# A change to a kernel

A Trainium2 kernel in Tile. Each change is traced through the code before it is run; then its result is given, and at the end why.

## The inputs

From the reference program:

~~~python
D_MODEL = 1024
BATCH = 1
SEQ = 2048
DEPTH = 1
D_MIX = D_MODEL
D_A = D_MIX // 2
D_B = D_MIX - D_A
CHUNK = 128
H_A = 4
HD_A = D_A // H_A
H_B = 4
HD_B = D_B // H_B
CONV_W = 31
D_FF = 4 * D_MODEL
IN_COLS = 2 * D_A + 2 * D_B
EPS = 1e-6
kernel_name = "hybrid_sgu_conformer_conv_block"
_drawn_inputs = setup_inputs
def setup_inputs(seed: int = 0) -> dict:
    key = jax.random.key(seed)
    ks = jax.random.split(key, 20)
    f32 = jnp.float32
    nrm = lambda k, shape, scale: jax.random.normal(k, shape, f32) * scale
    return {
        "x": jax.random.normal(ks[0], (BATCH, SEQ, D_MODEL), f32),
        "norm1_g": 1.0 + nrm(ks[1], (DEPTH, D_MODEL), 0.05),
        "w_in": nrm(ks[2], (DEPTH, D_MODEL, IN_COLS), D_MODEL ** -0.5),
        "sgu_ln_g": 1.0 + nrm(ks[3], (DEPTH, D_A), 0.05),
        "sgu_ln_b": nrm(ks[4], (DEPTH, D_A), 0.02),
        "sgu_w": nrm(ks[5], (DEPTH, H_A, CHUNK, CHUNK), CHUNK ** -0.5),
        "sgu_b": 1.0 + nrm(ks[6], (DEPTH, H_A, CHUNK), 0.1),
        "conv_w": nrm(ks[7], (DEPTH, CONV_W, D_B), CONV_W ** -0.5),
        "conv_b": nrm(ks[8], (DEPTH, D_B), 0.02),
        "conv_ln_g": 1.0 + nrm(ks[9], (DEPTH, D_B), 0.05),
        "conv_ln_b": nrm(ks[10], (DEPTH, D_B), 0.02),
        "w_out": nrm(ks[11], (DEPTH, D_MIX, D_MODEL), D_MIX ** -0.5),
        "norm2_g": 1.0 + nrm(ks[12], (DEPTH, D_MODEL), 0.05),
        "w_ff1": nrm(ks[13], (DEPTH, D_MODEL, D_FF), D_MODEL ** -0.5),
        "w_ff2": nrm(ks[14], (DEPTH, D_FF, D_MODEL), D_FF ** -0.5),
        "final_g": 1.0 + nrm(ks[15], (D_MODEL,), 0.05),
    }
def setup_inputs(seed=0):
    import zlib
    import numpy as np
    out = dict(_drawn_inputs(seed))
    spreads = {}
    factors = {'sgu_ln_g': 4.247,
     'sgu_ln_b': 24.792,
     'conv_b': 4.045,
     'conv_ln_b': 7.055,
     'conv_ln_g': 3.636,
     'sgu_b': 2.922}
    for name, (base, spread) in spreads.items():
        noise = np.random.default_rng([zlib.crc32(name.encode()), seed]).standard_normal(out[name].shape)
        drawn = base * np.exp(spread * noise) if base else spread * noise
        out[name] = __import__('jax').numpy.asarray(drawn.astype(out[name].dtype))
    for name, factor in factors.items():
        out[name] = (out[name] * factor).astype(out[name].dtype)
    return out
~~~

## The kernel

This version passes the check below.

~~~python
from contextlib import ExitStack
import concourse.bass as bass
import concourse.tile as tile
from concourse import mybir
from concourse.masks import make_identity
from concourse._compat import with_exitstack
F32 = mybir.dt.float32
F32R = mybir.dt.float32r
BF16 = mybir.dt.bfloat16
AF = mybir.ActivationFunctionType
ALU = mybir.AluOpType
P = 128
D = 1024
S = 2048
NB = 4
TB = 512
KD = D // P
NF = 32
TAPS = 31
HALO = TAPS - 1
EPS = 1e-6
V_G1, V_G2, V_LNG, V_LNB, V_CB, V_CG, V_CBE = 0, 8, 16, 20, 24, 28, 32
V_CW = 36
NV = V_CW + 4 * TAPS
@with_exitstack
def hybrid_block_kernel(
    ctx: ExitStack,
    tc: tile.TileContext,
    x: bass.AP,
    xt: bass.AP,
    w_ct: bass.AP,
    w_v: bass.AP,
    w_o: bass.AP,
    w_1: bass.AP,
    w_2: bass.AP,
    sgu_wt: bass.AP,
    sgu_b: bass.AP,
    vecs: bass.AP,
    final_g: bass.AP,
    out: bass.AP,
):
    nc = tc.nc
    const = ctx.enter_context(tc.tile_pool(name="const", bufs=1))
    main = ctx.enter_context(tc.tile_pool(name="main", bufs=31))
    t2 = ctx.enter_context(tc.tile_pool(name="t2", bufs=12))
    resid = ctx.enter_context(tc.tile_pool(name="resid", bufs=8))
    gpool = ctx.enter_context(tc.tile_pool(name="gpool", bufs=6))
    small = ctx.enter_context(tc.tile_pool(name="small", bufs=4))
    ps_mm = ctx.enter_context(tc.tile_pool(name="ps_mm", bufs=4, space=bass.MemoryType.PSUM))
    ps_cv = ctx.enter_context(tc.tile_pool(name="ps_cv", bufs=2, space=bass.MemoryType.PSUM))
    ps_tp = ctx.enter_context(tc.tile_pool(name="ps_tp", bufs=2, space=bass.MemoryType.PSUM))
    def big(name, dtype=F32):
        return main.tile([P, 1024], dtype, tag="big", name=name)
    def tmp(name, dtype=F32):
        return t2.tile([P, 512], dtype, tag="tmp", name=name)
    def mm_tile(name):
        return ps_mm.tile([P, 512], F32, tag="mm", name=name)
    def tp_tile(name):
        return ps_tp.tile([P, 512], F32, tag="tp", name=name)
    def split(src, hi, lo):
        nc.scalar.copy(hi, src)
        nc.gpsimd.tensor_tensor(lo, src, hi.bitcast(F32), op=ALU.subtract)
    def load_split(ap, name):
        raw = big(f"{name}_raw")
        nc.sync.dma_start(raw, ap)
        hi = big(f"{name}_hi", F32R)
        lo = big(f"{name}_lo", F32R)
        split(raw, hi, lo)
        return hi, lo
    def mm3(ps, terms):
        n = len(terms)
        for i, ((lh, ll), (rh, rl)) in enumerate(terms):
            nc.tensor.matmul(ps, lh, rh, start=(i == 0), stop=False)
            nc.tensor.matmul(ps, lh, rl, start=False, stop=False)
            nc.tensor.matmul(ps, ll, rh, start=False, stop=(i == n - 1))
    def pair(hl, sl):
        return hl[0][:, sl], hl[1][:, sl]
    ident = const.tile([P, P], F32, name="ident")
    make_identity(nc, ident)
    ones = const.tile([P, P], F32, name="ones")
    nc.vector.memset(ones, 1.0)
    nhalf = const.tile([P, 4], F32, name="nhalf")
    nc.vector.memset(nhalf, -0.5)
    vec = const.tile([P, NV], F32, name="vec")
    nc.sync.dma_start(vec, vecs)
    def v(off, j):
        return vec[:, off + j:off + j + 1]
    r1 = const.tile([P, 16], F32, name="r1")
    def rsqrt(dst, src, mul):
        ve = small.tile([P, 4], F32, tag="ve", name="ve")
        n = dst.shape[1]
        nc.vector.tensor_scalar(ve[:, :n], src, mul, EPS, op0=ALU.mult, op1=ALU.add)
        nc.gpsimd.tensor_tensor(dst, ve[:, :n], nhalf[:, :n], op=ALU.pow)
    def sumsq(dst, src):
        junk = t2.tile([P, 1024], BF16, tag="tmp", name="junk")
        nc.scalar.activation(junk, src, AF.Square, accum_out=dst)
    def norm1_stats(b):
        ss = small.tile([P, 4], F32, tag="ss", name="ss1")
        for i in range(4):
            xin = big("xin")
            nc.sync.dma_start(xin, x[(4 * b + i) * P:(4 * b + i + 1) * P, :])
            sumsq(ss[:, i:i + 1], xin)
        rsqrt(r1[:, 4 * b:4 * b + 4], ss, 1.0 / D)
    def make_h(b):
        ps = tp_tile("rbc")
        for i in range(4):
            dg = small.tile([P, P], F32, tag="dg", name="dg")
            nc.vector.tensor_scalar_mul(dg, ident, r1[:, 4 * b + i:4 * b + i + 1])
            nc.tensor.matmul(ps[:, i * P:(i + 1) * P], ones, dg, start=True, stop=True)
        h = []
        for kp in range(4):
            xk = big("xt")
            nc.sync.dma_start(xk, xt[b, kp].rearrange("p a t -> p (a t)"))
            hi, lo = big("h_hi", F32R), big("h_lo", F32R)
            for a in range(2):
                sl = slice(a * 512, a * 512 + 512)
                hf = tmp("hf")
                nc.vector.scalar_tensor_tensor(
                    hf, xk[:, sl], v(V_G1, 2 * kp + a), ps, op0=ALU.mult, op1=ALU.mult)
                split(hf, hi[:, sl], lo[:, sl])
                h.append((hi[:, sl], lo[:, sl]))
        return h
    def proj_cols(h, col, name):
        w = load_split(w_ct[col].rearrange("p k c -> p (k c)"), f"w{col}")
        ps = mm_tile(name)
        mm3(ps, [(pair(w, slice(k * P, k * P + P)), h[k]) for k in range(KD)])
        return ps
    prev_g = [None] * 4
    def stage_g(b, h, mix):
        for j in range(4):
            pg = proj_cols(h, 12 + j, "pg")
            sg = tmp("sg")
            nc.scalar.activation(sg, pg, AF.Sigmoid)
            pv = proj_cols(h, 8 + j, "pv")
            g = gpool.tile([P, HALO + TB], F32, tag="g", name="g")
            if b == 0:
                nc.gpsimd.memset(g[:, :HALO], 0.0)
            else:
                nc.gpsimd.tensor_copy(g[:, :HALO], prev_g[j][:, TB:])
            nc.vector.tensor_tensor(g[:, HALO:], pv, sg, op=ALU.mult)
            prev_g[j] = g
            conv(b, j, g, mix)
    def conv(b, j, g, mix):
        acc = ps_cv.tile([P, 512], F32, tag="cv", name="acc")
        c = tmp("c")
        cw = V_CW + j * TAPS
        nc.vector.tensor_scalar(
            acc, g[:, 0:TB], vec[:, cw:cw + 1], v(V_CB, j), op0=ALU.mult, op1=ALU.add)
        for k in range(1, TAPS):
            nc.vector.scalar_tensor_tensor(
                c if k == TAPS - 1 else acc, g[:, k:k + TB], vec[:, cw + k:cw + k + 1], acc,
                op0=ALU.mult, op1=ALU.add)
        pt = tp_tile("ct")
        st = small.tile([P, 4, 6], F32, tag="st", name="st")
        mv = small.tile([P, 4, 2], F32, tag="mv", name="mv")
        rs = small.tile([P, 4], F32, tag="rs", name="rs")
        ch = tmp("ch")
        for i in range(4):
            nc.tensor.transpose(pt[:, i * P:(i + 1) * P], c[:, i * P:(i + 1) * P], ident)
        for i in range(4):
            nc.vector.bn_stats(st[:, i, :], pt[:, i * P:(i + 1) * P])
            nc.vector.bn_aggr(mv[:, i, :], st[:, i, :])
        rsqrt(rs, mv[:, :, 1], 1.0)
        for i in range(4):
            nc.vector.tensor_scalar(
                ch[:, i * P:(i + 1) * P], pt[:, i * P:(i + 1) * P], mv[:, i, 0:1], rs[:, i:i + 1],
                op0=ALU.subtract, op1=ALU.mult)
        pb = tp_tile("cb")
        for i in range(4):
            nc.tensor.transpose(pb[:, i * P:(i + 1) * P], ch[:, i * P:(i + 1) * P], ident)
        y = tmp("y")
        nc.scalar.activation(y, pb, AF.Silu, scale=v(V_CG, j), bias=v(V_CBE, j))
        split(y, *mix[4 + j])
    def stage_v(b, h, mix):
        wv = []
        for kp in range(4):
            w = load_split(w_v[kp].rearrange("p a c -> p (a c)"), "wv")
            wv += [pair(w, slice(0, 512)), pair(w, slice(512, 1024))]
        vh = []
        for i in range(4):
            ps = mm_tile("pvv")
            mm3(ps, [((h[k][0][:, i * P:(i + 1) * P], h[k][1][:, i * P:(i + 1) * P]), wv[k])
                     for k in range(KD)])
            gv = tmp("gv")
            nc.scalar.activation(gv, ps, AF.Gelu)
            st = small.tile([P, 6], F32, tag="vst", name="vst")
            mv = small.tile([P, 2], F32, tag="vmv", name="vmv")
            rs = small.tile([P, 1], F32, tag="vrs", name="vrs")
            nc.vector.bn_stats(st, gv)
            nc.vector.bn_aggr(mv, st)
            rsqrt(rs, mv[:, 1:2], 1.0)
            vn = tmp("vn")
            nc.vector.tensor_scalar(
                vn, gv, mv[:, 0:1], rs, op0=ALU.subtract, op1=ALU.mult)
            vh.append(vn)
        for j in range(4):
            pu = proj_cols(h, j, "pu")
            u = tmp("u")
            nc.scalar.activation(u, pu, AF.Gelu)
            pm = tp_tile("sgu")
            for i in range(4):
                nc.tensor.matmul(
                    pm[:, i * P:(i + 1) * P], vh[i][:, j * P:(j + 1) * P], wt[:, j, :],
                    start=True, stop=True)
            pm3 = pm.rearrange("p (c t) -> p c t", t=P)
            nc.vector.scalar_tensor_tensor(
                pm3, pm3, v(V_LNG, j), cbias[:, j:j + 1, :].to_broadcast([P, 4, P]),
                op0=ALU.mult, op1=ALU.add)
            a = tmp("a")
            nc.vector.tensor_tensor(a, pm, u, op=ALU.mult)
            split(a, *mix[j])
    def mix_tiles():
        m = []
        for _ in range(4):
            hi, lo = big("m_hi", F32R), big("m_lo", F32R)
            for a in range(2):
                sl = slice(a * 512, a * 512 + 512)
                m.append((hi[:, sl], lo[:, sl]))
        return m
    def stage_o(b, mix):
        x2 = []
        for i in range(4):
            t = resid.tile([P, D], F32, tag="x2", name="x2")
            nc.sync.dma_start(t, x[(4 * b + i) * P:(4 * b + i + 1) * P, :])
            x2.append(t)
        for dh in range(2):
            wo = []
            for kp in range(4):
                w = load_split(w_o[dh, kp].rearrange("p a c -> p (a c)"), "wo")
                wo += [pair(w, slice(0, 512)), pair(w, slice(512, 1024))]
            for i in range(4):
                ps = mm_tile("po")
                mm3(ps, [((mix[k][0][:, i * P:(i + 1) * P], mix[k][1][:, i * P:(i + 1) * P]), wo[k])
                         for k in range(KD)])
                xs = x2[i][:, dh * 512:dh * 512 + 512]
                nc.vector.tensor_tensor(xs, ps, xs, op=ALU.add)
        return x2
    def stage_h(x2):
        h2 = []
        for i in range(4):
            ss = small.tile([P, 1], F32, tag="ss2", name="ss2")
            r2 = small.tile([P, 1], F32, tag="r2", name="r2")
            sumsq(ss, x2[i])
            rsqrt(r2, ss, 1.0 / D)
            t = big("h2")
            nc.scalar.activation(t, x2[i], AF.Copy, scale=r2)
            h2.append(t)
        ht = []
        for kp in range(4):
            hi, lo = big("h2_hi", F32R), big("h2_lo", F32R)
            for a in range(2):
                k = 2 * kp + a
                sl = slice(a * 512, a * 512 + 512)
                ps = tp_tile("ht")
                for i in range(4):
                    nc.tensor.transpose(
                        ps[:, i * P:(i + 1) * P], h2[i][:, k * P:(k + 1) * P], ident)
                nc.scalar.activation(hi[:, sl], ps, AF.Copy, scale=v(V_G2, k))
                nc.vector.scalar_tensor_tensor(
                    lo[:, sl], ps, v(V_G2, k), hi[:, sl].bitcast(F32),
                    op0=ALU.mult, op1=ALU.subtract)
                ht.append((hi[:, sl], lo[:, sl]))
        return ht
    CH = 2
    def load_w1(c):
        return [load_split(w_1[c * CH + f].rearrange("p k c -> p (k c)"), "w1") for f in range(CH)]
    def load_w2(c):
        return [load_split(w_2[c * CH + f], "w2") for f in range(CH)]
    def stage_f(half, x2s, hts):
        nchunk = NF // CH
        w1 = load_w1(0)
        for c in range(nchunk):
            w2 = load_w2(c)
            ft = []
            for t in range(2):
                fhi, flo = big("f_hi", F32R), big("f_lo", F32R)
                fk = []
                for f in range(CH):
                    ps = mm_tile("pf")
                    mm3(ps, [(pair(w1[f], slice(k * P, k * P + P)), hts[t][k]) for k in range(KD)])
                    r = tmp("r")
                    nc.scalar.activation(r, ps, AF.Relu)
                    fq = tmp("fq")
                    nc.vector.scalar_tensor_tensor(fq, ps, 0.0, r, op0=ALU.max, op1=ALU.mult)
                    sl = slice(f * 512, f * 512 + 512)
                    split(fq, fhi[:, sl], flo[:, sl])
                    fk.append((fhi[:, sl], flo[:, sl]))
                ft.append(fk)
            if c + 1 < nchunk:
                w1 = load_w1(c + 1)
            for t in range(2):
                for i in range(4):
                    for dh in range(2):
                        ps = mm_tile("py")
                        ds = slice(dh * 512, dh * 512 + 512)
                        mm3(ps, [(pair(ft[t][f], slice(i * P, (i + 1) * P)), pair(w2[f], ds))
                                 for f in range(CH)])
                        xs = x2s[t][i][:, ds]
                        nc.vector.tensor_tensor(xs, ps, xs, op=ALU.add)
                    if c == nchunk - 1:
                        finish(2 * half + t, i, x2s[t][i])
    def finish(b, i, x3):
        ss = small.tile([P, 1], F32, tag="ss3", name="ss3")
        r3 = small.tile([P, 1], F32, tag="r3", name="r3")
        sumsq(ss, x3)
        rsqrt(r3, ss, 1.0 / D)
        o = big("o")
        nc.vector.scalar_tensor_tensor(o, x3, r3, fg, op0=ALU.mult, op1=ALU.mult)
        nc.sync.dma_start(out[(4 * b + i) * P:(4 * b + i + 1) * P, :], o)
    norm1_stats(0)
    hs = {0: make_h(0)}
    wt = const.tile([P, 4, P], F32, name="wt")
    nc.sync.dma_start(wt, sgu_wt.rearrange("h s t -> s h t"))
    nc.gpsimd.affine_select(
        out=wt, in_=wt, pattern=[[0, 4], [1, P]], compare_op=ALU.is_ge, fill=0.0,
        base=0, channel_multiplier=-1)
    cbias = const.tile([P, 4, P], F32, name="cbias")
    nc.sync.dma_start(cbias, sgu_b.unsqueeze(0).to_broadcast([P, 4, P]))
    for j in range(4):
        ps = tp_tile("rowsum")
        nc.tensor.matmul(ps[:, :P], ones, wt[:, j, :], start=True, stop=True)
        nc.vector.scalar_tensor_tensor(
            cbias[:, j, :], ps[:, :P], v(V_LNB, j), cbias[:, j, :], op0=ALU.mult, op1=ALU.add)
    fg = const.tile([P, D], F32, name="fg")
    nc.sync.dma_start(fg, final_g.unsqueeze(0).to_broadcast([P, D]))
    for half in range(2):
        b0, b1 = 2 * half, 2 * half + 1
        if half:
            norm1_stats(b0)
            hs[b0] = make_h(b0)
        mix0 = mix_tiles()
        stage_g(b0, hs[b0], mix0)
        stage_v(b0, hs[b0], mix0)
        norm1_stats(b1)
        hs[b1] = make_h(b1)
        mix1 = mix_tiles()
        stage_g(b1, hs[b1], mix1)
        xa = stage_o(b0, mix0)
        stage_v(b1, hs[b1], mix1)
        h2a = stage_h(xa)
        xb = stage_o(b1, mix1)
        h2b = stage_h(xb)
        stage_f(half, [xa, xb], [h2a, h2b])
_INS = ["x", "xt", "w_ct", "w_v", "w_o", "w_1", "w_2", "sgu_wt", "sgu_b", "vecs", "final_g"]
def kernel(x, norm1_g, w_in, sgu_ln_g, sgu_ln_b, sgu_w, sgu_b, conv_w, conv_b,
           conv_ln_g, conv_ln_b, w_out, norm2_g, w_ff1, w_ff2, final_g):
    import numpy as np
    import concourse.bacc as bacc
    from concourse.bass_utils import run_bass_kernel_spmd
    def c(a):
        return np.ascontiguousarray(a)
    xs = np.asarray(x)[0]
    wi, wo = np.asarray(w_in)[0], np.asarray(w_out)[0]
    w1, w2 = np.asarray(w_ff1)[0], np.asarray(w_ff2)[0]
    def cols(a):
        return np.asarray(a)[0].reshape(-1, P).T
    cw = np.asarray(conv_w)[0].reshape(TAPS, 4, P).transpose(2, 1, 0).reshape(P, 4 * TAPS)
    arrays = {
        "x": c(xs),
        "xt": c(xs.reshape(NB, TB, 4, 2, P).transpose(0, 2, 4, 3, 1)),
        "w_ct": c(wi.reshape(KD, P, 16, P).transpose(2, 1, 0, 3)),
        "w_v": c(wi[:, 512:1024].reshape(4, 2, P, 512).transpose(0, 2, 1, 3)),
        "w_o": c(wo.reshape(4, 2, P, 2, 512).transpose(3, 0, 2, 1, 4)),
        "w_1": c(w1.reshape(KD, P, NF, P).transpose(2, 1, 0, 3)),
        "w_2": c(w2.reshape(NF, P, D)),
        "sgu_wt": c(np.asarray(sgu_w)[0].transpose(0, 2, 1)),
        "sgu_b": c(np.asarray(sgu_b)[0]),
        "vecs": c(np.concatenate(
            [cols(a) for a in (norm1_g, norm2_g, sgu_ln_g, sgu_ln_b, conv_b, conv_ln_g, conv_ln_b)]
            + [cw], axis=1)),
        "final_g": c(final_g),
    }
    nc = bacc.Bacc("TRN2", target_bir_lowering=False, num_devices=1)
    args, ins = [], {}
    for name in _INS:
        a = arrays[name]
        ins[f"in_{name}"] = a
        args.append(nc.dram_tensor(f"in_{name}", a.shape, mybir.dt.from_np(a.dtype), kind="ExternalInput").ap())
    o = nc.dram_tensor("out_0", (S, D), F32, kind="ExternalOutput").ap()
    with tile.TileContext(nc) as tc:
        hybrid_block_kernel(tc, *args, o)
    r = run_bass_kernel_spmd(nc, [ins], core_ids=[0])
    return r.results[0]["out_0"].reshape(1, S, D)
~~~

## The check

Each version is built for the chip and then run in the instruction-level simulator with its race detector on. The run must end, and the outputs must be finite and agree with the reference within bounds. A version can fail by a data race, a semaphore race, a deadlock, NaN or inf, wrong values, a read of memory that it has not written, or a refusal by the build. The simulator fills memory that was never written with NaN and refuses most reads of bytes that still belong to an earlier tile. Tile gives a tile its slot at its first write; tiles of one tag take their slots in the order in which the code first writes them, while other ready work may be reordered; a deadlock over slots is found when the kernel is built. The race detector takes semaphore waits and drains, with what follows from them, as order. Queue order serves between TensorE's matmuls and transposes, except in the row-tile case below; on another engine it does not order a compute instruction's write after an earlier compute instruction's read, whatever the distance. It also counts as data races, when nothing orders them, two engines on one PSUM bank and 32-partition quadrant, reads included; two matmuls from different row tiles of one tiling mode into one bank and quadrant; and two Pool instructions in which different Q7 cores both read or both write the same 16 partitions, the cores being counted from each operand's start partition. A wait on an engine's compute instruction covers its earlier compute instructions. Most reads of SBUF or PSUM bytes last written under another tensor's name are refused, padding included.

## Change 1, to the kernel above

~~~diff
--- before.py
+++ after.py
@@ -20,8 +20,19 @@
 HALO = TAPS - 1
 EPS = 1e-6
 V_G1, V_G2, V_LNG, V_LNB, V_CB, V_CG, V_CBE = 0, 8, 16, 20, 24, 28, 32
-V_CW = 36
+V_FG = 36
+V_CW = 44
 NV = V_CW + 4 * TAPS
+CH = 2
+W_SLOTS = 10
+R_SLOTS = 2
+A_SLOTS = 22
+G_SLOTS = 6
+T_SLOTS = 9
+AHEAD = 5
+BG = 7
+BG_F = 3
+CONV_LAG = 2
 @with_exitstack
 def hybrid_block_kernel(
     ctx: ExitStack,
@@ -36,167 +47,233 @@
     sgu_wt: bass.AP,
     sgu_b: bass.AP,
     vecs: bass.AP,
-    final_g: bass.AP,
     out: bass.AP,
 ):
     nc = tc.nc
     const = ctx.enter_context(tc.tile_pool(name="const", bufs=1))
-    main = ctx.enter_context(tc.tile_pool(name="main", bufs=31))
-    t2 = ctx.enter_context(tc.tile_pool(name="t2", bufs=12))
+    wpool = ctx.enter_context(tc.tile_pool(name="wpool", bufs=W_SLOTS))
+    rpool = ctx.enter_context(tc.tile_pool(name="rpool", bufs=R_SLOTS))
+    act = ctx.enter_context(tc.tile_pool(name="act", bufs=A_SLOTS))
     resid = ctx.enter_context(tc.tile_pool(name="resid", bufs=8))
-    gpool = ctx.enter_context(tc.tile_pool(name="gpool", bufs=6))
+    gpool = ctx.enter_context(tc.tile_pool(name="gpool", bufs=G_SLOTS))
+    t2 = ctx.enter_context(tc.tile_pool(name="t2", bufs=T_SLOTS))
     small = ctx.enter_context(tc.tile_pool(name="small", bufs=4))
     ps_mm = ctx.enter_context(tc.tile_pool(name="ps_mm", bufs=4, space=bass.MemoryType.PSUM))
     ps_cv = ctx.enter_context(tc.tile_pool(name="ps_cv", bufs=2, space=bass.MemoryType.PSUM))
     ps_tp = ctx.enter_context(tc.tile_pool(name="ps_tp", bufs=2, space=bass.MemoryType.PSUM))
-    def big(name, dtype=F32):
-        return main.tile([P, 1024], dtype, tag="big", name=name)
     def tmp(name, dtype=F32):
         return t2.tile([P, 512], dtype, tag="tmp", name=name)
     def mm_tile(name):
         return ps_mm.tile([P, 512], F32, tag="mm", name=name)
     def tp_tile(name):
         return ps_tp.tile([P, 512], F32, tag="tp", name=name)
+    def act_pair(name):
+        return (act.tile([P, 1024], F32R, tag="act", name=f"{name}_hi"),
+                act.tile([P, 1024], F32R, tag="act", name=f"{name}_lo"))
     def split(src, hi, lo):
         nc.scalar.copy(hi, src)
         nc.gpsimd.tensor_tensor(lo, src, hi.bitcast(F32), op=ALU.subtract)
-    def load_split(ap, name):
-        raw = big(f"{name}_raw")
-        nc.sync.dma_start(raw, ap)
-        hi = big(f"{name}_hi", F32R)
-        lo = big(f"{name}_lo", F32R)
-        split(raw, hi, lo)
-        return hi, lo
+    def halves(pair):
+        return [(pair[0][:, a * 512:a * 512 + 512], pair[1][:, a * 512:a * 512 + 512])
+                for a in range(2)]
     def mm3(ps, terms):
         n = len(terms)
         for i, ((lh, ll), (rh, rl)) in enumerate(terms):
             nc.tensor.matmul(ps, lh, rh, start=(i == 0), stop=False)
             nc.tensor.matmul(ps, lh, rl, start=False, stop=False)
             nc.tensor.matmul(ps, ll, rh, start=False, stop=(i == n - 1))
-    def pair(hl, sl):
+    def cut(hl, sl):
         return hl[0][:, sl], hl[1][:, sl]
+    def blk(hl, k):
+        return cut(hl, slice(k * P, k * P + P))
+    def col_ap(c):
+        return w_ct[c].rearrange("p k c -> p (k c)")
+    stream = []
+    order_g = [c for j in range(4) for c in (12 + j, 8 + j)]
+    def plan_g():
+        stream.extend(col_ap(c) for c in order_g)
+    def plan_v():
+        stream.extend(w_v[kp].rearrange("p a c -> p (a c)") for kp in range(4))
+        stream.extend(col_ap(j) for j in range(4))
+    def plan_o():
+        stream.extend(w_o[d].rearrange("p k c -> p (k c)") for d in range(KD))
+    def plan_f():
+        for c in range(NF // CH):
+            stream.extend(w_1[c * CH + f].rearrange("p k c -> p (k c)") for f in range(CH))
+            stream.extend(w_2[c * CH + f] for f in range(CH))
+    loaded = []
+    taken = [0]
+    def prefetch(n):
+        while len(loaded) < min(taken[0] + n, len(stream)):
+            hi = wpool.tile([P, 1024], F32R, tag="w", name="w_hi")
+            lo = wpool.tile([P, 1024], F32R, tag="w", name="w_lo")
+            raw = rpool.tile([P, 1024], F32, tag="raw", name="raw")
+            nc.sync.dma_start(raw, stream[len(loaded)])
+            split(raw, hi, lo)
+            loaded.append((hi, lo))
+    def next_w():
+        prefetch(AHEAD)
+        taken[0] += 1
+        return loaded[taken[0] - 1]
     ident = const.tile([P, P], F32, name="ident")
     make_identity(nc, ident)
     ones = const.tile([P, P], F32, name="ones")
     nc.vector.memset(ones, 1.0)
-    nhalf = const.tile([P, 4], F32, name="nhalf")
+    nhalf = const.tile([P, 1], F32, name="nhalf")
     nc.vector.memset(nhalf, -0.5)
     vec = const.tile([P, NV], F32, name="vec")
     nc.sync.dma_start(vec, vecs)
     def v(off, j):
         return vec[:, off + j:off + j + 1]
-    r1 = const.tile([P, 16], F32, name="r1")
-    def rsqrt(dst, src, mul):
+    def rsqrt(dst, src, mul, ve):
+        nc.vector.tensor_scalar(ve, src, mul, EPS, op0=ALU.mult, op1=ALU.add)
+        nc.gpsimd.tensor_tensor(dst, ve, nhalf.to_broadcast(list(dst.shape)), op=ALU.pow)
+    waiting, chains, tails = [], [], []
+    def conv_chain(j, g, done):
+        acc = ps_cv.tile([P, 512], F32, tag="cv", name="acc")
+        cw = V_CW + j * TAPS
+        nc.vector.tensor_scalar(
+            acc, g[:, 0:TB], vec[:, cw:cw + 1], v(V_CB, j), op0=ALU.mult, op1=ALU.add)
+        yield
+        c = None
+        for k in range(1, TAPS):
+            if k == TAPS - 1:
+                c = tmp("c")
+            nc.vector.scalar_tensor_tensor(
+                acc if c is None else c, g[:, k:k + TB], vec[:, cw + k:cw + k + 1], acc,
+                op0=ALU.mult, op1=ALU.add)
+            yield
+        tails.append([CONV_LAG, conv_tail(j, c, done)])
+    def conv_tail(j, c, done):
+        pt = tp_tile("ct")
+        st = small.tile([P, 4, 6], F32, tag="st", name="st")
+        mv = small.tile([P, 4, 2], F32, tag="mv", name="mv")
+        rs = small.tile([P, 4], F32, tag="rs", name="rs")
         ve = small.tile([P, 4], F32, tag="ve", name="ve")
-        n = dst.shape[1]
-        nc.vector.tensor_scalar(ve[:, :n], src, mul, EPS, op0=ALU.mult, op1=ALU.add)
-        nc.gpsimd.tensor_tensor(dst, ve[:, :n], nhalf[:, :n], op=ALU.pow)
-    def sumsq(dst, src):
-        junk = t2.tile([P, 1024], BF16, tag="tmp", name="junk")
-        nc.scalar.activation(junk, src, AF.Square, accum_out=dst)
+        ch = tmp("ch")
+        for i in range(4):
+            nc.tensor.transpose(pt[:, i * P:(i + 1) * P], c[:, i * P:(i + 1) * P], ident)
+        for i in range(4):
+            nc.vector.bn_stats(st[:, i, :], pt[:, i * P:(i + 1) * P])
+            nc.vector.bn_aggr(mv[:, i, :], st[:, i, :])
+        rsqrt(rs, mv[:, :, 1], 1.0, ve)
+        for i in range(4):
+            nc.vector.tensor_scalar(
+                ch[:, i * P:(i + 1) * P], pt[:, i * P:(i + 1) * P], mv[:, i, 0:1], rs[:, i:i + 1],
+                op0=ALU.subtract, op1=ALU.mult)
+        yield
+        pb = tp_tile("cb")
+        for i in range(4):
+            nc.tensor.transpose(pb[:, i * P:(i + 1) * P], ch[:, i * P:(i + 1) * P], ident)
+        y = gpool.tile([P, HALO + TB], F32, tag="g", name="y")
+        nc.scalar.activation(y[:, :TB], pb, AF.Silu, scale=v(V_CG, j), bias=v(V_CBE, j))
+        done(j, y[:, :TB])
+    def step(n):
+        for t in list(tails):
+            t[0] -= 1
+            if t[0] <= 0:
+                if next(t[1], 0) == 0:
+                    tails.remove(t)
+        for _ in range(n):
+            while len(chains) < 2 and waiting:
+                chains.append(waiting.pop(0))
+            if not chains:
+                return
+            ch = chains.pop(0)
+            if next(ch, 0) != 0:
+                chains.append(ch)
+    def flush():
+        while waiting or chains or tails:
+            step(BG)
     def norm1_stats(b):
         ss = small.tile([P, 4], F32, tag="ss", name="ss1")
-        for i in range(4):
-            xin = big("xin")
+        ve = small.tile([P, 4], F32, tag="ve", name="ve")
+        r1 = small.tile([P, 4], F32, tag="r1", name="r1")
+        for i in range(4):
+            xin = rpool.tile([P, 1024], F32, tag="raw", name="xin")
             nc.sync.dma_start(xin, x[(4 * b + i) * P:(4 * b + i + 1) * P, :])
-            sumsq(ss[:, i:i + 1], xin)
-        rsqrt(r1[:, 4 * b:4 * b + 4], ss, 1.0 / D)
+            junk = t2.tile([P, 1024], BF16, tag="tmp", name="junk")
+            nc.scalar.activation(junk, xin, AF.Square, accum_out=ss[:, i:i + 1])
+        rsqrt(r1, ss, 1.0 / D, ve)
+        return r1
+    def spread(r):
+        ps = tp_tile("rbc")
+        dg = tmp("dg")
+        for i in range(4):
+            nc.vector.tensor_scalar_mul(dg[:, i * P:(i + 1) * P], ident, r[:, i:i + 1])
+        nc.tensor.matmul(ps, ones, dg, start=True, stop=True)
+        return ps
     def make_h(b):
-        ps = tp_tile("rbc")
-        for i in range(4):
-            dg = small.tile([P, P], F32, tag="dg", name="dg")
-            nc.vector.tensor_scalar_mul(dg, ident, r1[:, 4 * b + i:4 * b + i + 1])
-            nc.tensor.matmul(ps[:, i * P:(i + 1) * P], ones, dg, start=True, stop=True)
+        ps = spread(norm1_stats(b))
         h = []
         for kp in range(4):
-            xk = big("xt")
-            nc.sync.dma_start(xk, xt[b, kp].rearrange("p a t -> p (a t)"))
-            hi, lo = big("h_hi", F32R), big("h_lo", F32R)
-            for a in range(2):
-                sl = slice(a * 512, a * 512 + 512)
+            for a, hl in enumerate(halves(act_pair("h"))):
                 hf = tmp("hf")
+                nc.sync.dma_start(hf, xt[b, kp, :, a, :])
                 nc.vector.scalar_tensor_tensor(
-                    hf, xk[:, sl], v(V_G1, 2 * kp + a), ps, op0=ALU.mult, op1=ALU.mult)
-                split(hf, hi[:, sl], lo[:, sl])
-                h.append((hi[:, sl], lo[:, sl]))
+                    hf, hf, v(V_G1, 2 * kp + a), ps, op0=ALU.mult, op1=ALU.mult)
+                split(hf, *hl)
+                h.append(hl)
         return h
-    def proj_cols(h, col, name):
-        w = load_split(w_ct[col].rearrange("p k c -> p (k c)"), f"w{col}")
+    def proj_cols(h, name):
+        w = next_w()
         ps = mm_tile(name)
-        mm3(ps, [(pair(w, slice(k * P, k * P + P)), h[k]) for k in range(KD)])
+        mm3(ps, [(blk(w, k), h[k]) for k in range(KD)])
         return ps
-    prev_g = [None] * 4
-    def stage_g(b, h, mix):
+    prev = [None] * 4
+    def stage_g(b, h, done):
         for j in range(4):
-            pg = proj_cols(h, 12 + j, "pg")
+            pg = proj_cols(h, "pg")
             sg = tmp("sg")
             nc.scalar.activation(sg, pg, AF.Sigmoid)
-            pv = proj_cols(h, 8 + j, "pv")
+            step(BG)
+            pv = proj_cols(h, "pv")
             g = gpool.tile([P, HALO + TB], F32, tag="g", name="g")
             if b == 0:
                 nc.gpsimd.memset(g[:, :HALO], 0.0)
             else:
-                nc.gpsimd.tensor_copy(g[:, :HALO], prev_g[j][:, TB:])
+                nc.gpsimd.tensor_copy(g[:, :HALO], prev[j])
             nc.vector.tensor_tensor(g[:, HALO:], pv, sg, op=ALU.mult)
-            prev_g[j] = g
-            conv(b, j, g, mix)
-    def conv(b, j, g, mix):
-        acc = ps_cv.tile([P, 512], F32, tag="cv", name="acc")
-        c = tmp("c")
-        cw = V_CW + j * TAPS
-        nc.vector.tensor_scalar(
-            acc, g[:, 0:TB], vec[:, cw:cw + 1], v(V_CB, j), op0=ALU.mult, op1=ALU.add)
-        for k in range(1, TAPS):
-            nc.vector.scalar_tensor_tensor(
-                c if k == TAPS - 1 else acc, g[:, k:k + TB], vec[:, cw + k:cw + k + 1], acc,
-                op0=ALU.mult, op1=ALU.add)
-        pt = tp_tile("ct")
-        st = small.tile([P, 4, 6], F32, tag="st", name="st")
-        mv = small.tile([P, 4, 2], F32, tag="mv", name="mv")
-        rs = small.tile([P, 4], F32, tag="rs", name="rs")
-        ch = tmp("ch")
-        for i in range(4):
-            nc.tensor.transpose(pt[:, i * P:(i + 1) * P], c[:, i * P:(i + 1) * P], ident)
-        for i in range(4):
-            nc.vector.bn_stats(st[:, i, :], pt[:, i * P:(i + 1) * P])
-            nc.vector.bn_aggr(mv[:, i, :], st[:, i, :])
-        rsqrt(rs, mv[:, :, 1], 1.0)
-        for i in range(4):
-            nc.vector.tensor_scalar(
-                ch[:, i * P:(i + 1) * P], pt[:, i * P:(i + 1) * P], mv[:, i, 0:1], rs[:, i:i + 1],
-                op0=ALU.subtract, op1=ALU.mult)
-        pb = tp_tile("cb")
-        for i in range(4):
-            nc.tensor.transpose(pb[:, i * P:(i + 1) * P], ch[:, i * P:(i + 1) * P], ident)
-        y = tmp("y")
-        nc.scalar.activation(y, pb, AF.Silu, scale=v(V_CG, j), bias=v(V_CBE, j))
-        split(y, *mix[4 + j])
+            if b < NB - 1:
+                prev[j] = small.tile([P, HALO], F32, tag="halo", name="halo", bufs=8)
+                nc.gpsimd.tensor_copy(prev[j], g[:, TB:])
+            waiting.append(conv_chain(j, g, done))
+            step(BG)
+    def new_mix():
+        return [None] * KD
+    def mix_part(mix, first):
+        for kp in range(2):
+            mix[first + 2 * kp:first + 2 * kp + 2] = halves(act_pair("m"))
     def stage_v(b, h, mix):
-        wv = []
+        ps = [mm_tile("pvv") for _ in range(4)]
         for kp in range(4):
-            w = load_split(w_v[kp].rearrange("p a c -> p (a c)"), "wv")
-            wv += [pair(w, slice(0, 512)), pair(w, slice(512, 1024))]
+            w = halves(next_w())
+            for i in range(4):
+                for a in range(2):
+                    k = 2 * kp + a
+                    (lh, ll), (rh, rl) = cut(h[k], slice(i * P, i * P + P)), w[a]
+                    nc.tensor.matmul(ps[i], lh, rh, start=(k == 0), stop=False)
+                    nc.tensor.matmul(ps[i], lh, rl, start=False, stop=False)
+                    nc.tensor.matmul(ps[i], ll, rh, start=False, stop=(k == KD - 1))
+            step(BG)
         vh = []
         for i in range(4):
-            ps = mm_tile("pvv")
-            mm3(ps, [((h[k][0][:, i * P:(i + 1) * P], h[k][1][:, i * P:(i + 1) * P]), wv[k])
-                     for k in range(KD)])
             gv = tmp("gv")
-            nc.scalar.activation(gv, ps, AF.Gelu)
+            nc.scalar.activation(gv, ps[i], AF.Gelu)
             st = small.tile([P, 6], F32, tag="vst", name="vst")
             mv = small.tile([P, 2], F32, tag="vmv", name="vmv")
             rs = small.tile([P, 1], F32, tag="vrs", name="vrs")
+            ve = small.tile([P, 1], F32, tag="vve", name="vve")
             nc.vector.bn_stats(st, gv)
             nc.vector.bn_aggr(mv, st)
-            rsqrt(rs, mv[:, 1:2], 1.0)
+            rsqrt(rs, mv[:, 1:2], 1.0, ve)
             vn = tmp("vn")
             nc.vector.tensor_scalar(
                 vn, gv, mv[:, 0:1], rs, op0=ALU.subtract, op1=ALU.mult)
             vh.append(vn)
-        for j in range(4):
-            pu = proj_cols(h, j, "pu")
-            u = tmp("u")
-            nc.scalar.activation(u, pu, AF.Gelu)
+        mix_part(mix, 0)
+        late = []
+        def gate(j, u):
             pm = tp_tile("sgu")
             for i in range(4):
                 nc.tensor.matmul(
@@ -206,109 +283,110 @@
             nc.vector.scalar_tensor_tensor(
                 pm3, pm3, v(V_LNG, j), cbias[:, j:j + 1, :].to_broadcast([P, 4, P]),
                 op0=ALU.mult, op1=ALU.add)
-            a = tmp("a")
-            nc.vector.tensor_tensor(a, pm, u, op=ALU.mult)
-            split(a, *mix[j])
-    def mix_tiles():
-        m = []
-        for _ in range(4):
-            hi, lo = big("m_hi", F32R), big("m_lo", F32R)
-            for a in range(2):
-                sl = slice(a * 512, a * 512 + 512)
-                m.append((hi[:, sl], lo[:, sl]))
-        return m
-    def stage_o(b, mix):
-        x2 = []
-        for i in range(4):
-            t = resid.tile([P, D], F32, tag="x2", name="x2")
-            nc.sync.dma_start(t, x[(4 * b + i) * P:(4 * b + i + 1) * P, :])
-            x2.append(t)
-        for dh in range(2):
-            wo = []
-            for kp in range(4):
-                w = load_split(w_o[dh, kp].rearrange("p a c -> p (a c)"), "wo")
-                wo += [pair(w, slice(0, 512)), pair(w, slice(512, 1024))]
-            for i in range(4):
-                ps = mm_tile("po")
-                mm3(ps, [((mix[k][0][:, i * P:(i + 1) * P], mix[k][1][:, i * P:(i + 1) * P]), wo[k])
-                         for k in range(KD)])
-                xs = x2[i][:, dh * 512:dh * 512 + 512]
-                nc.vector.tensor_tensor(xs, ps, xs, op=ALU.add)
-        return x2
-    def stage_h(x2):
-        h2 = []
-        for i in range(4):
-            ss = small.tile([P, 1], F32, tag="ss2", name="ss2")
-            r2 = small.tile([P, 1], F32, tag="r2", name="r2")
-            sumsq(ss, x2[i])
-            rsqrt(r2, ss, 1.0 / D)
-            t = big("h2")
-            nc.scalar.activation(t, x2[i], AF.Copy, scale=r2)
-            h2.append(t)
+            nc.vector.tensor_tensor(u, pm, u, op=ALU.mult)
+            split(u, *mix[j])
+        for j in range(4):
+            pu = proj_cols(h, "pu")
+            u = tmp("u")
+            nc.scalar.activation(u, pu, AF.Gelu)
+            if late:
+                gate(*late.pop())
+            late.append((j, u))
+            step(BG)
+        return lambda: gate(*late.pop())
+    def put_mix(mix):
+        def done(j, y):
+            split(y, *mix[4 + j])
+        return done
+    def rms_begin():
+        return {"acc": None, "sq": None}
+    def rms_add(state, src):
+        sq = tmp("sq")
+        nc.scalar.activation(sq, src, AF.Square)
+        if state["acc"] is None:
+            state["acc"] = sq
+        else:
+            nc.gpsimd.tensor_tensor(state["acc"], state["acc"], sq, op=ALU.add)
+    def rms_end(state):
+        ps = tp_tile("ssum")
+        for i in range(4):
+            nc.tensor.matmul(ps[:, i:i + 1], state["acc"][:, i * P:(i + 1) * P], ones[:, 0:1],
+                             start=True, stop=True)
+        ve = small.tile([P, 4], F32, tag="ve", name="ve")
+        r = small.tile([P, 4], F32, tag="r1", name="r")
+        rsqrt(r, ps[:, 0:4], 1.0 / D, ve)
+        return spread(r)
+    def load_resid(b):
+        xr = []
+        for kp in range(4):
+            t = resid.tile([P, 1024], F32, tag="xr", name="xr")
+            nc.sync.dma_start(t, xt[b, kp].rearrange("p a t -> p (a t)"))
+            xr += [t[:, 0:512], t[:, 512:1024]]
+        return xr
+    def stage_o(b, mix, xr):
+        sums = rms_begin()
+        for d in range(KD):
+            w = next_w()
+            ps = mm_tile("po")
+            mm3(ps, [(blk(w, k), mix[k]) for k in range(KD)])
+            nc.vector.tensor_tensor(xr[d], ps, xr[d], op=ALU.add)
+            rms_add(sums, xr[d])
+            step(BG)
+        return sums
+    def stage_h(xr, sums):
+        rb = rms_end(sums)
         ht = []
         for kp in range(4):
-            hi, lo = big("h2_hi", F32R), big("h2_lo", F32R)
-            for a in range(2):
+            for a, hl in enumerate(halves(act_pair("h2"))):
                 k = 2 * kp + a
-                sl = slice(a * 512, a * 512 + 512)
-                ps = tp_tile("ht")
-                for i in range(4):
-                    nc.tensor.transpose(
-                        ps[:, i * P:(i + 1) * P], h2[i][:, k * P:(k + 1) * P], ident)
-                nc.scalar.activation(hi[:, sl], ps, AF.Copy, scale=v(V_G2, k))
+                hf = tmp("hf")
                 nc.vector.scalar_tensor_tensor(
-                    lo[:, sl], ps, v(V_G2, k), hi[:, sl].bitcast(F32),
-                    op0=ALU.mult, op1=ALU.subtract)
-                ht.append((hi[:, sl], lo[:, sl]))
+                    hf, xr[k], v(V_G2, k), rb, op0=ALU.mult, op1=ALU.mult)
+                split(hf, *hl)
+                ht.append(hl)
         return ht
-    CH = 2
-    def load_w1(c):
-        return [load_split(w_1[c * CH + f].rearrange("p k c -> p (k c)"), "w1") for f in range(CH)]
-    def load_w2(c):
-        return [load_split(w_2[c * CH + f], "w2") for f in range(CH)]
-    def stage_f(half, x2s, hts):
+    def stage_f(half, xrs, hts):
         nchunk = NF // CH
-        w1 = load_w1(0)
+        sums = [rms_begin(), rms_begin()]
         for c in range(nchunk):
-            w2 = load_w2(c)
+            w1 = [next_w() for _ in range(CH)]
             ft = []
             for t in range(2):
-                fhi, flo = big("f_hi", F32R), big("f_lo", F32R)
                 fk = []
+                pairs = [hl for _ in range(CH // 2) for hl in halves(act_pair("f"))]
                 for f in range(CH):
                     ps = mm_tile("pf")
-                    mm3(ps, [(pair(w1[f], slice(k * P, k * P + P)), hts[t][k]) for k in range(KD)])
+                    mm3(ps, [(blk(w1[f], k), hts[t][k]) for k in range(KD)])
                     r = tmp("r")
                     nc.scalar.activation(r, ps, AF.Relu)
-                    fq = tmp("fq")
-                    nc.vector.scalar_tensor_tensor(fq, ps, 0.0, r, op0=ALU.max, op1=ALU.mult)
-                    sl = slice(f * 512, f * 512 + 512)
-                    split(fq, fhi[:, sl], flo[:, sl])
-                    fk.append((fhi[:, sl], flo[:, sl]))
+                    hl = pairs[f]
+                    nc.vector.scalar_tensor_tensor(r, ps, 0.0, r, op0=ALU.max, op1=ALU.mult)
+                    split(r, *hl)
+                    fk.append(hl)
+                    step(BG_F)
                 ft.append(fk)
-            if c + 1 < nchunk:
-                w1 = load_w1(c + 1)
+            w2 = [next_w() for _ in range(CH)]
             for t in range(2):
-                for i in range(4):
-                    for dh in range(2):
-                        ps = mm_tile("py")
-                        ds = slice(dh * 512, dh * 512 + 512)
-                        mm3(ps, [(pair(ft[t][f], slice(i * P, (i + 1) * P)), pair(w2[f], ds))
-                                 for f in range(CH)])
-                        xs = x2s[t][i][:, ds]
-                        nc.vector.tensor_tensor(xs, ps, xs, op=ALU.add)
+                for d in range(KD):
+                    ps = mm_tile("py")
+                    mm3(ps, [(blk(w2[f], d), ft[t][f]) for f in range(CH)])
+                    nc.vector.tensor_tensor(xrs[t][d], ps, xrs[t][d], op=ALU.add)
                     if c == nchunk - 1:
-                        finish(2 * half + t, i, x2s[t][i])
-    def finish(b, i, x3):
-        ss = small.tile([P, 1], F32, tag="ss3", name="ss3")
-        r3 = small.tile([P, 1], F32, tag="r3", name="r3")
-        sumsq(ss, x3)
-        rsqrt(r3, ss, 1.0 / D)
-        o = big("o")
-        nc.vector.scalar_tensor_tensor(o, x3, r3, fg, op0=ALU.mult, op1=ALU.mult)
-        nc.sync.dma_start(out[(4 * b + i) * P:(4 * b + i + 1) * P, :], o)
-    norm1_stats(0)
+                        rms_add(sums[t], xrs[t][d])
+                    if d % 4 == 3:
+                        step(BG_F)
+                if c == nchunk - 1:
+                    finish(2 * half + t, xrs[t], sums[t])
+    def finish(b, xr, sums):
+        rb = rms_end(sums)
+        for k in range(KD):
+            nc.vector.scalar_tensor_tensor(
+                xr[k], xr[k], v(V_FG, k), rb, op0=ALU.mult, op1=ALU.mult)
+            nc.sync.dma_start(out[k * P:(k + 1) * P, b * TB:(b + 1) * TB], xr[k])
+    plan_g(); plan_v(); plan_g(); plan_o(); plan_v(); plan_g(); plan_o(); plan_f()
+    plan_v(); plan_g(); plan_o(); plan_v(); plan_o(); plan_f()
     hs = {0: make_h(0)}
+    prefetch(3)
     wt = const.tile([P, 4, P], F32, name="wt")
     nc.sync.dma_start(wt, sgu_wt.rearrange("h s t -> s h t"))
     nc.gpsimd.affine_select(
@@ -321,27 +399,53 @@
         nc.tensor.matmul(ps[:, :P], ones, wt[:, j, :], start=True, stop=True)
         nc.vector.scalar_tensor_tensor(
             cbias[:, j, :], ps[:, :P], v(V_LNB, j), cbias[:, j, :], op0=ALU.mult, op1=ALU.add)
-    fg = const.tile([P, D], F32, name="fg")
-    nc.sync.dma_start(fg, final_g.unsqueeze(0).to_broadcast([P, D]))
-    for half in range(2):
-        b0, b1 = 2 * half, 2 * half + 1
-        if half:
-            norm1_stats(b0)
-            hs[b0] = make_h(b0)
-        mix0 = mix_tiles()
-        stage_g(b0, hs[b0], mix0)
-        stage_v(b0, hs[b0], mix0)
-        norm1_stats(b1)
-        hs[b1] = make_h(b1)
-        mix1 = mix_tiles()
-        stage_g(b1, hs[b1], mix1)
-        xa = stage_o(b0, mix0)
-        stage_v(b1, hs[b1], mix1)
-        h2a = stage_h(xa)
-        xb = stage_o(b1, mix1)
-        h2b = stage_h(xb)
-        stage_f(half, [xa, xb], [h2a, h2b])
-_INS = ["x", "xt", "w_ct", "w_v", "w_o", "w_1", "w_2", "sgu_wt", "sgu_b", "vecs", "final_g"]
+    mix = [new_mix() for _ in range(NB)]
+    xr = [None] * NB
+    sums = [None] * NB
+    kept = {}
+    def with_part(b):
+        def done(j, y):
+            if mix[b][4] is None:
+                mix_part(mix[b], 4)
+            put_mix(mix[b])(j, y)
+        return done
+    def keep(j, y):
+        kept[j] = y
+    stage_g(0, hs[0], with_part(0))
+    hs[1] = make_h(1)
+    fin = stage_v(0, hs[0], mix[0])
+    stage_g(1, hs[1], with_part(1))
+    fin()
+    xr[0] = load_resid(0)
+    sums[0] = stage_o(0, mix[0], xr[0])
+    hs[2] = make_h(2)
+    fin = stage_v(1, hs[1], mix[1])
+    stage_g(2, hs[2], keep)
+    fin()
+    h2a = stage_h(xr[0], sums[0])
+    xr[1] = load_resid(1)
+    sums[1] = stage_o(1, mix[1], xr[1])
+    h2b = stage_h(xr[1], sums[1])
+    stage_f(0, xr[0:2], [h2a, h2b])
+    hs[2] = make_h(2)
+    fin = stage_v(2, hs[2], mix[2])
+    hs[3] = make_h(3)
+    stage_g(3, hs[3], with_part(3))
+    fin()
+    mix_part(mix[2], 4)
+    for j in range(4):
+        put_mix(mix[2])(j, kept[j])
+    xr[2] = load_resid(2)
+    sums[2] = stage_o(2, mix[2], xr[2])
+    fin = stage_v(3, hs[3], mix[3])
+    h2a = stage_h(xr[2], sums[2])
+    fin()
+    flush()
+    xr[3] = load_resid(3)
+    sums[3] = stage_o(3, mix[3], xr[3])
+    h2b = stage_h(xr[3], sums[3])
+    stage_f(1, xr[2:4], [h2a, h2b])
+_INS = ["x", "xt", "w_ct", "w_v", "w_o", "w_1", "w_2", "sgu_wt", "sgu_b", "vecs"]
 def kernel(x, norm1_g, w_in, sgu_ln_g, sgu_ln_b, sgu_w, sgu_b, conv_w, conv_b,
            conv_ln_g, conv_ln_b, w_out, norm2_g, w_ff1, w_ff2, final_g):
     import numpy as np
@@ -360,15 +464,14 @@
         "xt": c(xs.reshape(NB, TB, 4, 2, P).transpose(0, 2, 4, 3, 1)),
         "w_ct": c(wi.reshape(KD, P, 16, P).transpose(2, 1, 0, 3)),
         "w_v": c(wi[:, 512:1024].reshape(4, 2, P, 512).transpose(0, 2, 1, 3)),
-        "w_o": c(wo.reshape(4, 2, P, 2, 512).transpose(3, 0, 2, 1, 4)),
+        "w_o": c(wo.reshape(KD, P, KD, P).transpose(2, 1, 0, 3)),
         "w_1": c(w1.reshape(KD, P, NF, P).transpose(2, 1, 0, 3)),
         "w_2": c(w2.reshape(NF, P, D)),
         "sgu_wt": c(np.asarray(sgu_w)[0].transpose(0, 2, 1)),
         "sgu_b": c(np.asarray(sgu_b)[0]),
         "vecs": c(np.concatenate(
             [cols(a) for a in (norm1_g, norm2_g, sgu_ln_g, sgu_ln_b, conv_b, conv_ln_g, conv_ln_b)]
-            + [cw], axis=1)),
-        "final_g": c(final_g),
+            + [np.asarray(final_g).reshape(-1, P).T, cw], axis=1)),
     }
     nc = bacc.Bacc("TRN2", target_bir_lowering=False, num_devices=1)
     args, ins = [], {}
@@ -376,8 +479,8 @@
         a = arrays[name]
         ins[f"in_{name}"] = a
         args.append(nc.dram_tensor(f"in_{name}", a.shape, mybir.dt.from_np(a.dtype), kind="ExternalInput").ap())
-    o = nc.dram_tensor("out_0", (S, D), F32, kind="ExternalOutput").ap()
+    o = nc.dram_tensor("out_0", (D, S), F32, kind="ExternalOutput").ap()
     with tile.TileContext(nc) as tc:
         hybrid_block_kernel(tc, *args, o)
     r = run_bass_kernel_spmd(nc, [ins], core_ids=[0])
-    return r.results[0]["out_0"].reshape(1, S, D)
+    return c(r.results[0]["out_0"].T).reshape(1, S, D)
~~~

### Trace

1. The diff, hunk by hunk.
   - Constants: `V_FG` is inserted and `V_CW = 44`, so `vec` is 168 columns. Slot counts and the pacing constants `AHEAD`, `BG`, `CONV_LAG` appear.
   - Pools: `main` becomes `wpool` (10), `rpool` (2) and `act` (22); `t2` goes from 12 to 9; tag `g` now also holds `y`.
   - `stream`, `prefetch` and `next_w`: weights come in planned order.
   - `rsqrt`: `ve` is passed in and `nhalf` is broadcast.
   - The convolution becomes generators (`conv_chain`, `conv_tail`) driven by `step`.
   - `norm1_stats`, `spread`, `make_h`: one 512-column matmul; the xt DMA goes straight into `hf`.
   - `stage_g`, `stage_v`: halo copies in tag `halo`; four `pvv` banks open; delayed `gate`.
   - `rms_*`, `stage_o`, `stage_h`, `stage_f`, `finish`: transposed residual and a (D, S) output.
   - Main sequence: `with_part`, `keep`, one `flush`. Host: new `w_o` layout, final_g in `vecs`, output transposed.

2. SBUF space, per partition, padded to 32 bytes. Constants: 512+512+32+672+2048+2048 = 5824. Then w 40960, raw 8192, act 90112, xr 32768, g 6×2176 = 13056, tmp 18432. In `small`, st is 96 and nine other tags are 32 each, times 4 = 1536, plus halo 8×128 = 1024. The total is 211904. The Trainium skill gives 224 KiB less 16 KiB of descriptor scratch, about 208 KiB. It fits by about 900 bytes. PSUM is 4+2+2 = 8 banks.

3. Does the weight stream match its use? The plan is g,v,g,o,v,g,o,f,v,g,o,v,o,f. The calls are g0,v0,g1,o0,v1,g2,o1,f0,v2,g3,o2,v3,o3,f1. They match, and inside g the order (12+j, 8+j) is pg, then pv. In `stage_f` two `next_w` calls come before any use, so six pairs are wanted with five available. The sixth pair waits for the `pf` matmuls, which need only pairs already loaded. No cycle.

4. New operands. `rsqrt(r, ps[:, 0:4], ...)` has VectorE read PSUM and write SBUF; the Pool `pow` then reads `ve` and `nhalf`, both SBUF. The `acc` seed and updates are VectorE only. `spread` writes 512 fp32 columns, one bank. In `stage_v` each `ps[i]` is its own bank with `start=(k == 0)`, so one group never clears another's bits. Legal.

5. Act slots early on: h0 8 + h1 8 = 16, the first conv pair of mix[0] makes 18, and `gate(0)` makes 20. The second conv pair comes in `stage_g(1)`, after h0's last reader. Later, h1 8 + h2 8 + m1b 4 + 2 = 22. In `stage_f`, 16 + 4 fits. No excess that depends on itself.

6. Tag `g` in `stage_g(3)`: four kept `y` plus g0 and g1 fill six slots, while g2 is written before chain 0 ends in the code. Can this close a cycle? Chain 0's remaining reads need only g0, `acc` and one tmp slot. Live tmp is four `vn`, one `u`, two `sg` and `c` = 8 of 9. Those reads are ready work and can run first, freeing g0. The kept `y` also drain through `put_mix` independently. No cycle.

7. Is every part of mix[0] written before `stage_o(0, mix[0], xr[0])`? There is no `flush()` before it, so this depends on counts. A chain has 1 + 30 yields; its 32nd `next` runs `tails.append([CONV_LAG, ...])`. In `stage_g(0)` the first step returns empty, leaving seven steps of 7 = calls 1–49.
   - Chain 0 runs alone on calls 1–14, then on 15, 17, ..., 49: 14 + 18 = 32. It ends at call 49.
   - Chain 1 has 17 calls (16..48) and needs 15 more: 50, 52, ..., 78. It ends at call 78.
   - Chain 2 has 14 calls (51..77) and needs 18: 79, ..., 113. It ends at call 113.
   - Chain 3 has 17 calls (80..112) and needs 15: 114, ..., 142. It ends at call 142.

8. Placing those calls: `stage_v(0)` has 4 + 4 steps, calls 50–105. `stage_g(1)` has eight steps: 106–112, 113–119, 120–126, 127–133, 134–140, 141–147, 148–154, 155–161. `waiting` receives chain 4 after the first of them, so chain 3 does alternate from call 114. Call 142 falls in step six.

9. Tail of chain 3. `step` handles tails before chains. Step seven: `t[0]` goes 2 to 1, nothing runs. Step eight: it reaches 0, and the first part of `conv_tail` runs up to its `yield`. The second part, with `done(j, y[:, :TB])`, needs a ninth step. `stage_g(1)` has no ninth. `fin()` runs one `gate` and no step; `load_resid(0)` has none.

10. In `stage_o`, trip d = 0, the order is `w = next_w()`, `mm3(ps, [(blk(w, k), mix[k]) for k in range(KD)])`, the add, `rms_add`, then `step(BG)`. So the k = 7 matmuls on `mix[0][7]` are emitted before `split(y, *mix[4 + 3])`.

11. Could `mix[0][7]` be None, or already filled? `with_part` ran `mix_part(mix[b], 4)` at the first done, so it is a view: columns 512–1023 of the second pair. Chain 2's tail ran its parts in steps four and five of `stage_g(1)` and wrote only columns 0–511, which is `mix[0][6]`. Those tiles therefore hold slots, while the other half has no write under their names. Tile derives dependencies from code order, so the later split becomes a write after this read and nothing makes the matmul wait for it. Those bytes are either never written or left by an earlier act tile such as one of h0. Both count as the same refused read.

12. Remaining places, briefly. The kept `y` of batch 2 are finished by the many `stage_f(0)` steps. Before `stage_o(3)` a `flush()` drains everything. For `stage_o(0)` no such line exists. Host layouts: w_o[d] as (p, k, c) matches `blk(w, k)`, and out rows k*P with columns b*TB match the final transpose.

13. Weighing: no space or slot refusal at build was found. The first fault met is in the first output projection: d = 0, k = 7 reads the half tile of conv group 3 one step before it is produced. It follows from fixed counts, so it holds on every schedule. NaN or wrong numbers would be only its consequence; the forecast is a refused read of unwritten or stale bytes.

Verdict before the run: it reads memory that it has not written, or goes out of bounds (chance of passing: 4 in 100).

### Result

The version read memory that it had not written, or went out of bounds.

~~~text
RuntimeError: Attempt to read data for sbuf tensor m_hi_761 (id: 134) accessed memory that's potentially conflicting with
  - h_lo_128 (line 72, id: 23)
~~~

## Trying a fix

Steps 9 to 11 found this fault. `m_hi_761` is the act tile behind `mix[0][7]`, and `h_lo_128` is the earlier act tile whose bytes remain in its unwritten half. The repair must supply the ninth step before `stage_o(0, mix[0], xr[0])`, keeping later convolutions interleaved.

~~~diff
--- before.py
+++ after.py
@@ -417,4 +417,5 @@
     stage_g(1, hs[1], with_part(1))
     fin()
+    step(BG)
     xr[0] = load_resid(0)
     sums[0] = stage_o(0, mix[0], xr[0])
~~~

The added step resumes chain 3's tail, so its split precedes the k = 7 matmuls. Batch 1 still needs 256 calls in total, now reached in step five of `stage_v(1)`; its last split falls in step eight, before `stage_o(1)`. Batch 2 is kept and batch 3 flushed. Act stays within 22 slots, and tmp peaks near its nine. A later fault hidden by the first abort is the main risk, judged moderate. Chance of passing: 85 in 100.

The patched version passed the check.

The run confirms that one more step before `stage_o(0, mix[0], xr[0])` cures the fault; the patched version was not run on a chip. The overlap is kept; seven convolution calls move ahead of `stage_o(0)`. "Batch 1 still needs 256 calls in total" is false: batches 0 and 1 together need 8 × 32 = 256. The cure rests on `BG` and `CONV_LAG`; `stage_o(1)` likewise has no completion test.

## Why change 1 failed

The rule is in the check: most reads of bytes last written under another tensor's name are refused. Tile orders accesses by the code, so a split emitted after the matmuls cannot be waited for by them. A chip would be harmed: by the code, the product is emitted ahead of its producer and takes stale data (not run). The earlier passing kernel called `conv(b, j, g, mix)` inline, so `split(y, *mix[4 + j])` always preceded `stage_o`.

The trace in hindsight. Steps 7 to 11 decided it, and their counts hold when recounted. Step 11's second alternative, bytes "left by an earlier act tile such as one of h0", is what the message shows. The result also bears on the slot questions of steps 3, 5 and 6: a deadlock over slots is found at the build, and this version was refused only at a read in the simulator, so no build-time cycle exists there. The patched version keeps those lines and passed.

To carry over. When inline work becomes generators advanced by paced `step` calls, count the calls, lag included, up to each consumer of their results; where no `flush` or completion test stands before it, a result that the consumer reads may still be unwritten.
